# A change to a kernel

A Trainium2 kernel in Tile. Each change is traced through the code before it is run; then its result is given, and at the end why.

## The inputs

From the reference program:

~~~python
D_MODEL = 1024
BATCH = 1
SEQ = 512
DEPTH = 1
HEAD_DIM = 64
MIX_WIDTH = D_MODEL
N_GROUPS = 4
GROUP_WIDTH = MIX_WIDTH // N_GROUPS
HEADS_PER_GROUP = GROUP_WIDTH // HEAD_DIM
FOX_HEADS = HEADS_PER_GROUP
MOBA_HEADS = HEADS_PER_GROUP
SB_HEADS = HEADS_PER_GROUP
SWA_HEADS = HEADS_PER_GROUP
SWA_KV_HEADS = SWA_HEADS // 2
SWA_KV_WIDTH = SWA_KV_HEADS * HEAD_DIM
QUERY_BLOCK = 128
MOBA_BLOCK = 256
MOBA_TOPK = 3
MOBA_QUERY_CHUNK = 32
SWA_WINDOW = 128
NUM_BUCKETS = 32
REL_MAX_DISTANCE = 1024
RMS_EPS = 1e-6
FORGET_BIAS_INIT = 2.0
NEG_INF = -1e30
ATTN_SCALE = HEAD_DIM ** -0.5
SPLIT_SIZES = (
    GROUP_WIDTH, GROUP_WIDTH, GROUP_WIDTH, FOX_HEADS, GROUP_WIDTH,
    GROUP_WIDTH, GROUP_WIDTH, GROUP_WIDTH, GROUP_WIDTH,
    GROUP_WIDTH, GROUP_WIDTH, GROUP_WIDTH, GROUP_WIDTH,
    GROUP_WIDTH, SWA_KV_WIDTH, SWA_KV_WIDTH, GROUP_WIDTH,
)
IN_WIDTH = sum(SPLIT_SIZES)
kernel_name = 'hybrid_fox_moba_stickbreak_swa_block'
_drawn_inputs = setup_inputs
def setup_inputs(seed: int = 0) -> dict:
    key = jax.random.key(seed)
    ks = jax.random.split(key, 10)
    x = jax.random.normal(ks[0], (BATCH, SEQ, D_MODEL), jnp.float32)
    norm_gain = 1.0 + 0.02 * jax.random.normal(ks[1], (DEPTH, D_MODEL), jnp.float32)
    w_in = jax.random.normal(ks[2], (DEPTH, D_MODEL, IN_WIDTH), jnp.float32) * D_MODEL ** -0.5
    b_forget = FORGET_BIAS_INIT + 0.1 * jax.random.normal(ks[3], (DEPTH, FOX_HEADS), jnp.float32)
    fox_qk_gain = 1.0 + 0.02 * jax.random.normal(ks[4], (DEPTH, 2, HEAD_DIM), jnp.float32)
    moba_qk_gain = 1.0 + 0.02 * jax.random.normal(ks[5], (DEPTH, 2, HEAD_DIM), jnp.float32)
    swa_qk_gain = 1.0 + 0.02 * jax.random.normal(ks[6], (DEPTH, 2, HEAD_DIM), jnp.float32)
    sinks = 0.5 * jax.random.normal(ks[7], (DEPTH, SWA_HEADS), jnp.float32)
    w_out = jax.random.normal(ks[8], (DEPTH, MIX_WIDTH, D_MODEL), jnp.float32) * MIX_WIDTH ** -0.5
    rel_bias = 0.1 * jax.random.normal(ks[9], (NUM_BUCKETS, MOBA_HEADS + SWA_HEADS), jnp.float32)
    return {'x': x, 'norm_gain': norm_gain, 'w_in': w_in, 'b_forget': b_forget,
            'fox_qk_gain': fox_qk_gain, 'moba_qk_gain': moba_qk_gain, 'swa_qk_gain': swa_qk_gain,
            'sinks': sinks, 'w_out': w_out, 'rel_bias': rel_bias}
def setup_inputs(seed=0):
    import zlib
    import numpy as np
    out = dict(_drawn_inputs(seed))
    spreads = {}
    factors = {'norm_gain': 6.858,
     'b_forget': 6.71,
     'fox_qk_gain': 8.0,
     'moba_qk_gain': 8.0,
     'swa_qk_gain': 8.0,
     'sinks': 8.0,
     'rel_bias': 8.0}
    for name, (base, spread) in spreads.items():
        noise = np.random.default_rng([zlib.crc32(name.encode()), seed]).standard_normal(out[name].shape)
        drawn = base * np.exp(spread * noise) if base else spread * noise
        out[name] = __import__('jax').numpy.asarray(drawn.astype(out[name].dtype))
    for name, factor in factors.items():
        out[name] = (out[name] * factor).astype(out[name].dtype)
    return out
~~~

## The kernel

This version passes the check below. Parts that the changes do not touch are left out, as marked.

~~~python
from contextlib import ExitStack
import numpy as np
import concourse.bass as bass
import concourse.tile as tile
from concourse import mybir
from concourse.masks import make_identity
from concourse._compat import with_exitstack
F32 = mybir.dt.float32
F32R = mybir.dt.float32r
BF16 = mybir.dt.bfloat16
AF = mybir.ActivationFunctionType
ALU = mybir.AluOpType
AX = mybir.AxisListType
P = 128
T = 512
D = 1024
NT = T // P
NK = D // P
HD = 64
EPS = 1e-6
# ... lines 21 to 33 stand in the diff
WPRIO = 0
FQK, FVF, FG = 0, 512, 772
MQK, MV, MG = 1028, 1540, 1796
SQK, SV, SG = 2052, 2564, 2820
WQKV, WG = 3076, 3588
def _segoff(i):
    return sum(P * (NT - a) for a in range(i))
@with_exitstack
def block_kernel(ctx, tc, x, w_in, w_out, norm_gain, b_forget, fox_gain, moba_gain, swa_gain,
                 sinks, rel_ext, onehot, out):
    nc = tc.nc
    ctx.enter_context(nc.allow_non_contiguous_dma(reason="small vectors and bias bands"))
    slots = {}
    class Pool:
        def __init__(self, name, **kw):
            self.name = name
            self.pool = ctx.enter_context(tc.tile_pool(name=name, bufs=1, **kw))
        def tile(self, shape, dtype, tag, name, bufs=1):
            t = self.pool.tile(shape, dtype, tag=tag, name=name, bufs=bufs)
            slots[t.name] = (self.name + "." + tag, bufs, len(slots))
            return t
    pool = Pool
    cp = pool("const")
    wp = pool("w")
    sb = pool("sb")
    ps = pool("ps", space=bass.MemoryType.PSUM)
    dp = pool("dram", space=bass.MemoryType.DRAM)
    def pj(name):
        return ps.tile([P, 512], F32, tag="pj", name=name, bufs=NPJ)
    def sc(name):
        return ps.tile([P, 512], F32, tag="sc", name=name, bufs=NSC)
    def tp(name):
        return ps.tile([P, 512], F32, tag="tp", name=name, bufs=NTP)
    def pv(name):
        return ps.tile([P, 512], F32, tag="pv", name=name, bufs=1)
    def hi_copy(dst, src, scale=1.0):
        nc.scalar.activation(dst, src, AF.Copy if isinstance(scale, float) else AF.Identity,
                             scale=scale)
    def lo_part(dst, src, hi, scale=1.0):
        if isinstance(scale, float) and scale == 1.0:
            nc.vector.tensor_tensor(dst, src, hi.bitcast(F32), op=ALU.subtract)
        else:
# ... lines 76 to 87 stand in the diff
    nc.vector.memset(one, 1.0)
    class WSet:
        def __init__(self, name, c0, n):
            self.name, self.c0, self.n = name, c0, n
            self.kn = 2 if n > 300 else 4 if n == 256 else 3
            self.ks = [(k, min(k + self.kn, NK)) for k in range(0, NK, self.kn)]
            self.ch = {}
        def src(self, c):
            k0, k1 = self.ks[c]
            v = w_in[k0 * P:k1 * P, self.c0:self.c0 + self.n]
            return v.rearrange("(a p) n -> p a n", p=P), (k1 - k0, self.n)
        def get(self, k):
            c, kk = k // self.kn, k % self.kn
            return self.ch[c][0][:, kk, :], self.ch[c][1][:, kk, :]
    class OSet:
        name, ks = "o", [(k, k + 1) for k in range(NK)]
        ch = {}
        def src(self, c):
            r0 = erow[eorder[c][0]] + eorder[c][1] * P
            return w_out[r0:r0 + P, None, :].rearrange("p a n -> p a n"), (1, D)
# ... lines 108 to 110 left out
    order = [WSet("sv", SV, 256), WSet("sqk", SQK, 512), WSet("fqk", FQK, 512),
# ... lines 112 to 114 left out
    byname = {o.name: o for o in order}
    order = [byname[n] for n in ("sv sqk " + ORDER + " o").split()]
    sets = {s.name: s for s in order}
    chunks = [(s, c) for s in order for c in range(len(s.ks))]
    raws = {}
    wstate = {"raw": 0, "split": 0}
    def load_raw():
        n = wstate["raw"]
        if n == len(chunks):
            return
        wstate["raw"] += 1
        s, c = chunks[n]
# ... lines 127 to 133 stand in the diff
        if n == len(chunks):
            return
        wstate["split"] += 1
        s, c = chunks[n]
        with tc.high_priority(offset=WPRIO if n >= NW else 0):
            while wstate["raw"] < min(n + NRAW, len(chunks)):
                load_raw()
            rv = raws.pop((s.name, c))
            nn = rv.shape[2]
            if s is oset and c >= NW:
                big = sb.tile([P, 2, D], F32R, tag="xh" if c < NW + 2 else "xl", name=f"wo{c}",
                              bufs=2)
                hi, lo = big[:, 0, :], big[:, 1, :]
            else:
                hi = wp.tile([P, 1024], F32R, tag="wh", name=f"wh_{s.name}{c}", bufs=NW)
                lo = wp.tile([P, 1024], F32R, tag="wl", name=f"wl_{s.name}{c}", bufs=NW)
# ... lines 150 to 160 stand in the diff
        xt.append([])
        for h in range(2):
# ... lines 163 to 211 stand in the diff
        g = cp.tile([P, 2], F32, tag=f"g{name}", name=f"g{name}")
        for h in range(2):
            nc.sync.dma_start(g[h * 64:(h + 1) * 64, :], src.rearrange("a d -> d a"))
        nc.gpsimd.tensor_scalar(g[:, 0:1], g[:, 0:1], scale, None, op0=ALU.mult)
        return g
    bf = cp.tile([P, 4], F32, tag="bf", name="bf")
    nc.sync.dma_start(bf, b_forget.to_broadcast([P, 4]))
    sk = cp.tile([P, 4], F32, tag="sk", name="sk")
    nc.sync.dma_start(sk, sinks.to_broadcast([P, 4]))
    nsk = cp.tile([P, 4], F32, tag="nsk", name="nsk")
    nc.gpsimd.tensor_scalar(nsk, sk, -1.0, None, op0=ALU.mult)
    gain = {"f": col_gain(fox_gain, "f", HD ** -0.5), "m": col_gain(moba_gain, "m", HD ** -0.5),
            "w": col_gain(swa_gain, "w", HD ** -0.5)}
    def mm3(dst, ah, al, bh, bl, first, last):
        nc.tensor.matmul(dst, ah, bh, start=first, stop=False)
        nc.tensor.matmul(dst, ah, bl, start=False, stop=False)
        nc.tensor.matmul(dst, al, bh, start=False, stop=last)
    def proj(name, step, nsteps, natural):
        s = sets[name]
        a = pj(f"p_{name}{step}")
        if natural:
            a = a[:, :s.n]
        c = slice(step * P, (step + 1) * P)
        for k in range(NK):
            h, l = X(k)
            wh, wl = s.get(k)
            if natural:
                mm3(a, h[:, c], l[:, c], wh, wl, k == 0, k == NK - 1)
            else:
                mm3(a, wh[:, c], wl[:, c], h, l, k == 0, k == NK - 1)
            if step == nsteps - 1 and k + 1 in [e for _, e in s.ks]:
                advance()
        return a
    def qk_nat(g, t, a, nkv):
        nat = sb.tile([P, 512], F32, tag="nat", name=f"nat_{g}{t}", bufs=NNAT)
        nh = 4 + nkv
        av = a[:, :nh * 64].rearrange("p (h d) -> p h d", d=HD)
        sq = sb.tile([P, nh, HD], F32, tag="wk", name=f"sq_{g}{t}", bufs=3)
# ... lines 250 to 256 stand in the diff
        else:
            qv = nat[:, 0:256].rearrange("p (h d) -> p h d", d=HD)
            kv = nat[:, 256:512].rearrange("p (h r d) -> p h r d", r=2, d=HD)
            nc.vector.tensor_tensor(qv, av[:, :4], r[:, 0:4, None].to_broadcast([P, 4, HD]),
                                    op=ALU.mult)
            nc.vector.tensor_tensor(kv, av[:, 4:, None, :].to_broadcast([P, nkv, 2, HD]),
                                    r[:, 4:, None, None].to_broadcast([P, nkv, 2, HD]),
                                    op=ALU.mult)
        return nat
    def v_split(g, j, a, nkv):
        vt = sb.tile([P, 512], F32R, tag="v", name=f"v_{g}{j}", bufs=NV)
        if nkv == 4:
# ... lines 269 to 281 stand in the diff
        return s if isinstance(s, float) else s[rows]
    def q_pair(g, pr, pt):
        s = HD ** -0.5 if g == "s" else gain[g][:, 0:1]
        Q = []
        for h, (mine, other) in enumerate(((LO_, UP), (UP, LO_))):
            q = sb.tile([P, T], F32R, tag="qs", name=f"qs_{g}{pr}{h}", bufs=4)
            hi_copy(q[mine], pt[mine], sl(s, mine))
            lo_part(q[other], pt[mine], q[mine], sl(s, mine))
            Q.append(q)
        return Q
    def k_pair(g, pr, pt):
        s = 1.0 if g == "s" else gain[g][:, 1:2]
        kh = [sb.tile([P, T], F32R, tag="kh", name=f"kh_{g}{pr}{h}", bufs=4) for h in range(2)]
        kl = sb.tile([P, T], F32R, tag="kl", name=f"kl_{g}{pr}", bufs=2)
        hi_copy(kh[0], pt, s)
        lo_part(kl, pt, kh[0], s)
        hi_copy(kh[1][UP], pt[UP], sl(s, UP))
        hi_copy(kh[1][LO_], pt[UP], sl(s, UP))
        hi_copy(kh[0][UP], pt[LO_], sl(s, LO_))
        return [(kh[h], kl[r], r) for h, r in enumerate((LO_, UP))]
    def k_shared(g, kv, pt):
        s = gain[g][:, 1:2]
        kh = sb.tile([P, T], F32R, tag="kh", name=f"kh_{g}{kv}", bufs=4)
        kl = sb.tile([P, T], F32R, tag="kl", name=f"kl_{g}{kv}", bufs=2)
        hi_copy(kh, pt, s)
        lo_part(kl, pt, kh, s)
        return [(kh, kl[r], r) for r in (LO_, UP)]
    def qk_heads(g, src, nkv):
        if g == "s":
            return [(Q[h], K[h]) for Q, K in src for h in range(2)]
        res = []
        for pr in range(2):
            pt = []
            for c0, n in ((pr * P, "q"), (256 + pr * P, "k")):
                a = tp(f"{n}T_{g}{pr}")
                for t in range(NT):
                    nc.tensor.transpose(a[:, t * P:(t + 1) * P], src[t][:, c0:c0 + P], ident)
                pt.append(a)
            Q = q_pair(g, pr, pt[0])
            K = (k_pair if nkv == 4 else k_shared)(g, pr, pt[1])
# ... lines 322 to 325 left out
    def finish_head(g, h, pt_, V, vcol):
        acc = pv(f"o_{g}{h}")
        js = list(range(NT - 1, -1, -1))
        for n, j in enumerate(js):
            th, tl, (i0, i1) = pt_[j]
            lhs = V[j][:, vcol:vcol + 128]
            dst = acc[:, i0 * P:i1 * P]
            nc.tensor.matmul(dst, lhs, th, start=(n == 0), stop=False, skip_group_check=True)
            nc.tensor.matmul(dst, lhs, tl, start=False, stop=(n == len(js) - 1),
                             skip_group_check=True)
        return acc
    def out_half(g, h, acc):
        if h % 2 == 0:
            held[g, h // 2] = sb.tile([P, T], F32, tag="yh", name=f"oc_{g}{h // 2}", bufs=9)
        oc = held[g, h // 2]
        main, low = (slice(0, 64), slice(64, 128)) if h % 2 == 0 else (slice(64, 128),
                                                                       slice(0, 64))
# ... lines 343 to 360 left out
    def pt_tiles(g, h, pm, blocks):
        res = {}
        for j in range(NT - 1, -1, -1):
            isee = [i for i in range(j + 1) if j - i < blocks[i][1]]
            n = len(isee) * P
            pt = tp(f"pT_{g}{h}{j}")[:, :n]
# ... lines 367 to 371 left out
            hi_copy(th, pt)
            lo_part(tl, pt, th)
            res[j] = (th, tl, (isee[0], isee[-1] + 1))
            yield res
    def softmax_head(g, h, Q, K, V, vcol, bias, nblk):
        pm = sb.tile([P, 1280], F32, tag="pm", name=f"pm_{g}{h}", bufs=2)
        off, blocks = 0, {}
        for i in range(NT):
            w = nblk(i)
            n = w * P
            blocks[i] = (off, w)
            s = scores(g, h, i, n, Q, K)
            seg = pm[:, off:off + n]
            nm = cp.tile([P, 1], F32, tag="nm", name=f"nm_{g}{h}{i}", bufs=4)
            sm = cp.tile([P, 1], F32, tag="sm", name=f"sm_{g}{h}{i}", bufs=4)
            init = nsk[:, h:h + 1] if g == "w" else 3.0e38
            nc.vector.tensor_tensor_reduce(seg, s, bias(i, n), scale=-1.0, scalar=init,
                                           op0=ALU.add, op1=ALU.min, accum_out=nm)
            nc.scalar.activation(seg, seg, AF.Exp, scale=-1.0, bias=nm, accum_out=sm)
            if g == "w":
                es = cp.tile([P, 1], F32, tag="es", name=f"es_{g}{h}{i}", bufs=2)
                nc.scalar.activation(es, sk[:, h:h + 1], AF.Exp, bias=nm)
                nc.vector.tensor_tensor(sm, sm, es, op=ALU.add)
            nc.vector.reciprocal(sm, sm)
            nc.vector.tensor_scalar(seg, seg, sm, None, op0=ALU.mult)
            off += n
            yield
        for res in pt_tiles(g, h, pm, blocks):
            yield
        out_half(g, h, finish_head(g, h, res, V, vcol))
        yield
    def sb_head(g, h, Q, K, V, vcol):
        pm = sb.tile([P, 1280], F32, tag="pm", name=f"pm_{g}{h}", bufs=2)
        blocks = {}
        for i in range(NT):
            n = (NT - i) * P
            off = _segoff(i)
            blocks[i] = (off, NT - i)
            z = scores(g, h, i, n, Q, K)
            seg = pm[:, off:off + n]
            l = sb.tile([P, T], F32, tag="wk", name=f"l_{h}{i}", bufs=3)[:, :n]
            nc.scalar.activation(l, z, AF.Abs)
            nc.scalar.activation(l, l, AF.Exp, scale=-1.0)
            nc.scalar.activation(l, l, AF.Ln, bias=one)
            nc.vector.scalar_tensor_tensor(l, z, 0.0, l, op0=ALU.max, op1=ALU.add)
            nc.gpsimd.affine_select(l[:, :P], l[:, :P], pattern=[[1, P]], base=-1,
                                    channel_multiplier=-1, compare_op=ALU.is_ge, fill=0.0)
            nc.vector.tensor_tensor_scan(seg, l, l, 0.0, ALU.add, ALU.bypass)
            nc.vector.tensor_tensor(seg, z, seg, op=ALU.subtract)
            nc.gpsimd.affine_select(seg[:, :P], seg[:, :P], pattern=[[1, P]], base=-1,
                                    channel_multiplier=-1, compare_op=ALU.is_ge, fill=NEG)
            nc.scalar.activation(seg, seg, AF.Exp)
            yield
        for res in pt_tiles(g, h, pm, blocks):
            yield
        out_half(g, h, finish_head(g, h, res, V, vcol))
        yield
    held = {}
    done_pairs = []
    def attention(g, nats, V, nkv):
        if g == "f":
            yield from fox_prep()
        for h, (Q, K) in enumerate(qk_heads(g, nats, nkv)):
            if nkv == 4:
                vcol = h * 128
            else:
                vcol = (h // 2) * 192 + (h % 2) * 64
            if g == "s":
                yield from sb_head(g, h, Q, K, V, vcol)
            else:
                if g == "f":
                    fox_bias(h)
                    bias = lambda i, n, h=h: fxb[h, i][:, :n]
                    nblk = lambda i: NT - i
                elif g == "m":
                    load_band("m", h, T, "band", 2)
                    bias = lambda i, n, h=h: band["m", h][:, :n]
                    nblk = lambda i: NT - i
                else:
                    load_band("w", h, 256, "band", 2)
                    bias = lambda i, n, h=h: band["w", h][:, :n]
                    nblk = lambda i: min(2, NT - i)
                yield from softmax_head(g, h, Q, K, V, vcol, bias, nblk)
            if h % 2 == 1:
                if g == "w":
                    pair_out(g, h // 2, held[g, h // 2])
                else:
                    done_pairs.append((g, h // 2))
                yield
    fsp = cp.tile([P, NT, 4], F32, tag="fsp", name="fsp")
    scol = cp.tile([P, NT, 4], F32, tag="scol", name="scol")
    fxb = {}
    fbc = {}
    def fox_prep():
        v = cp.tile([P, NT, 4], F32, tag="fv", name="fv")
        nc.vector.tensor_tensor(v, fsp, bf[:, None, :].to_broadcast([P, NT, 4]), op=ALU.add)
        nc.vector.tensor_scalar(v, v, -1.0, None, op0=ALU.mult)
        l = cp.tile([P, NT, 4], F32, tag="fl", name="fl")
        nc.scalar.activation(l, v, AF.Abs)
        nc.scalar.activation(l, l, AF.Exp, scale=-1.0)
        nc.scalar.activation(l, l, AF.Ln, bias=one)
        nc.vector.scalar_tensor_tensor(v, v, 0.0, l, op0=ALU.max, op1=ALU.add)
        pt = tp("fT")
        for t in range(NT):
            nc.tensor.transpose(pt[:4, t * P:(t + 1) * P], v[:, t, :], ident)
        row = sb.tile([4, T], F32, tag="lc", name="frow")
        nc.vector.tensor_copy(row, pt[:4, :])
        S = sb.tile([4, T], F32, tag="fxb0", name="fS")
        nc.vector.memset(S[:, 0:1], 0.0)
        nc.vector.tensor_tensor_scan(S[:, 1:T], row[:, 0:T - 1], row[:, 0:T - 1], 0.0, ALU.add,
                                     ALU.bypass)
        sd = dp.tile([4, T], F32, tag="sd", name="sd")
        nc.sync.dma_start(sd, S)
        fbc["sd"] = sd
        pt = tp("fTc")
        for t in range(NT):
            nc.tensor.transpose(pt[:, t * 4:(t + 1) * 4], S[:, t * P:(t + 1) * P], ident[:4, :4])
        nc.vector.tensor_copy(scol, pt[:, :16].rearrange("p (t h) -> p t h", h=4))
        yield
    def fox_bias(h):
        bc = sb.tile([P, T], F32, tag="band", name=f"fbc{h}", bufs=2)
        nc.sync.dma_start(bc, fbc["sd"][h:h + 1, :].to_broadcast([P, T]))
        for i in range(NT):
            n = (NT - i) * P
            b = sb.tile([P, n], F32, tag=f"fxb{i}", name=f"fxb{h}{i}", bufs=1)
            nc.gpsimd.tensor_scalar(b, bc[:, i * P:], -1.0, scol[:, i, h:h + 1],
                                    op0=ALU.mult, op1=ALU.add)
# ... lines 499 to 504 left out
    def rel_rows():
        re = cp.tile([34, 8], F32, tag="re", name="re")
        nc.sync.dma_start(re, rel_ext)
        oh = sb.tile([34, LSIZE], F32, tag="pm", name="oh", bufs=2)
        nc.sync.dma_start(oh, onehot)
        row = sb.tile([8, LSIZE], F32, tag="pm", name="relrow", bufs=2)
        for c0, c1 in ((0, 512), (512, LSIZE)):
            a = sc(f"rel{c0}")
            nc.tensor.matmul(a[:8, :c1 - c0], re, oh[:, c0:c1], start=True, stop=True)
            nc.vector.tensor_copy(row[:, c0:c1], a[:8, :c1 - c0])
        for h0, g, n in ((0, "m", LSIZE), (4, "w", 384)):
            nc.scalar.dma_start(rd[g], row[h0:h0 + 4, None, :n].to_broadcast([4, P, n]))
    def load_band(g, h, n, tag, bufs=1):
        b = sb.tile([P, n], F32, tag=tag, name=f"band_{g}{h}", bufs=bufs)
        ap = rd[g][:, :, :]
        w = rd[g].shape[2]
        nc.sync.dma_start(b, bass.AP(ap.tensor, ap.offset + h * P * w + 127,
# ... lines 522 to 524 left out
    def out_tile(t, half, ns, name):
        a = pj(f"{name}{t}{half}")
        c = slice(half * 512, (half + 1) * 512)
        r = slice(t * P, (t + 1) * P)
        for m, n in enumerate(ns):
            yh, yl = ytile[eorder[n]]
            wh, wl = (v[:, 0, :] for v in oset.ch[n])
            mm3(a, yh[:, r], yl[:, r], wh[:, c], wl[:, c], m == 0, m == len(ns) - 1)
        return a
    def qk_steps(g, name, nkv, nats):
        for t in range(NT):
            nats.append(qk_nat(g, t, proj(name, t, NT, True), nkv))
            yield
    def v_steps(g, name, V):
# ... lines 539 to 559 stand in the diff
        tc.add_manual_dep(getattr(i, "ins", i), getattr(j, "ins", j).name,
                          mybir.DependencyInfo(mybir.DependencyClass.NoSync,
                                               mybir.DependencyReason.DATA), reason="table")
    def weave(a, b, na, nb):
        done = 0
        for i in range(na):
            next(a, None)
            want = (i + 1) * nb // na
            while done < want:
                next(b, None)
                done += 1
        for _ in a:
            pass
        for _ in b:
            pass
    def chain(*its):
        for it in its:
            yield from it
    rel_rows()
    nats = {g: [] for g in "sfmw"}
    V = {g: [] for g in "sfmw"}
# ... lines 581 to 588 stand in the diff
    state = {"credit": 0.0, "queue": ["s", "f", "m", "w"], "ready": {"s"}}
    def attend(units):
        state["credit"] += units * RATE
        while state["queue"] and state["queue"][0] in state["ready"] and state["credit"] >= 1:
            try:
                next(att[state["queue"][0]])
                state["credit"] -= 1
            except StopIteration:
                state["queue"].pop(0)
        state["credit"] = min(state["credit"], 1.0)
    def y_some():
        for e in eorder[:6]:
            if e in done_pairs and e not in ytile and state.get("silu"):
                pair_out(*e, held[e])
    def w_steps():
        for t in range(NT):
            a = proj("wqkv", t, NT, True)
            nats["w"].append(qk_nat("w", t, a, 2))
            V["w"].append(v_split("w", t, a[:, 384:512], 2))
            yield
    gs = {}
    for n in ORDER.split():
        if n[1:] == "g":
            for e in range(2):
                gate_step(n[0], e)
                attend(1.0)
            if len(gates) == 8:
                silu_all()
                state["silu"] = True
                y_some()
        else:
            g = n[0]
            st = {"qk": lambda: qk_steps(g, n, 4, nats[g]), "v": lambda: v_steps(g, n, V[g]),
                  "vf": lambda: v_steps(g, n, V[g]), "qkv": w_steps}[n[1:]]
            for _ in st():
                attend(1.0 if "qk" in n else 0.5)
                y_some()
            if "v" in n:
                state["ready"].add(g)
    while state["queue"][0] != "w":
        attend(1)
        y_some()
    while wstate["split"] < len(chunks):
        advance()
    for t in range(NT):
        xr = wp.tile([P, D], F32, tag="raw", name=f"xr{t}", bufs=NRAW)
        nc.sync.dma_start(xr, x[t * P:(t + 1) * P, :])
        for half in range(2):
            a = out_tile(t, half, range(6), "o1")
            c = slice(half * 512, (half + 1) * 512)
            if t < 2:
                if not xres:
                    big = sb.tile([P, 4, 512], F32, tag="xl", name="part", bufs=2)
                part = big[:, 2 * t + half, :]
            else:
                part = sb.tile([P, 512], F32, tag="nat", name=f"part{t}{half}", bufs=NNAT)
            nc.vector.tensor_tensor(part, a, xr[:, c], op=ALU.add)
            xres[t, half] = part
            attend(OUTU)
            y_some()
    while state["queue"]:
        attend(1)
    for t in range(NT):
        for half in range(2):
            a = out_tile(t, half, range(6, 8), "o2")
            c = slice(half * 512, (half + 1) * 512)
            o = xres[t, half]
# ... lines 656 to 663 stand in the diff
    bucket = np.searchsorted(np.array(bounds), np.clip(dist, 0, T - 1), side="right") - 1
    oh = np.zeros((34, LSIZE), np.float32)
    oh[bucket, np.arange(LSIZE)] = dist >= 0
    oh[32] = np.where(dist >= 0, 0.0, NEG)
    oh[33] = np.where((dist >= 0) & (dist < 128), 0.0, NEG)
    return oh
def kernel(**inputs):
    import concourse.bacc as bacc
    from concourse.bass_utils import run_bass_kernel_spmd as run
    f = lambda n: np.asarray(inputs[n], dtype=np.float32)
    pick = np.zeros((2, 8), np.float32)
    pick[0, :4] = 1.0
    pick[1, 4:] = 1.0
    arrays = {
        "x": np.ascontiguousarray(f("x")[0, ::-1]),
        "w_in": f("w_in")[0],
        "w_out": f("w_out")[0],
        "norm_gain": f("norm_gain"),
# ... lines 682 to 686 left out
        "rel_ext": np.concatenate([f("rel_bias"), pick]),
        "onehot": _onehot(),
    }
    arrays = {k: np.ascontiguousarray(v) for k, v in arrays.items()}
    nc = bacc.Bacc("TRN2", target_bir_lowering=False, num_devices=1)
    args = [nc.dram_tensor("in_" + k, v.shape, F32, kind="ExternalInput").ap()
            for k, v in arrays.items()]
    args.append(nc.dram_tensor("out_0", (T, D), F32, kind="ExternalOutput").ap())
    with tile.TileContext(nc) as tc:
        block_kernel(tc, *args)
    r = run(nc, [{"in_" + k: v for k, v in arrays.items()}], core_ids=[0])
    return np.ascontiguousarray(r.results[0]["out_0"][::-1])[None]
~~~

## The check

Each version is built for the chip and then run in the instruction-level simulator with its race detector on. The run must end, and the outputs must be finite and agree with the reference within bounds. A version can fail by a data race, a semaphore race, a deadlock, NaN or inf, wrong values, a read of memory that it has not written, or a refusal by the build. The simulator fills memory that was never written with NaN and refuses most reads of bytes that still belong to an earlier tile. Tile gives a tile its slot at its first write; tiles of one tag take their slots in the order in which the code first writes them, while other ready work may be reordered; a deadlock over slots is found when the kernel is built.

## Change 1, to the kernel above

~~~diff
--- before.py
+++ after.py
@@ -21,13 +21,14 @@
 NEG = -1e30
 LSIZE = 640
 NRAW = 3
+CUT = 2
 NPJ = 3
 NSC = 2
 NTP = 2
 NW = 5
 NV = 8
 RATE = 6.0
-POOLLO = lambda n: False
+POOLLO = lambda n: True
 OUTU = 1.0
 ORDER = "fqk fvf sg fg mqk mv mg wg wqkv"
 NNAT = 4
@@ -76,12 +77,10 @@
             nc.vector.scalar_tensor_tensor(dst, src, scale, hi.bitcast(F32), op0=ALU.mult,
                                            op1=ALU.subtract)
     nc.scalar.preload_act_table_set("natural_log_exp_and_others")
-    grow = sb.tile([1, D], F32, tag="pm", name="grow", bufs=2)
-    nc.sync.dma_start(grow, norm_gain)
+    grow = cp.tile([NK, P], F32, tag="grow", name="grow")
+    nc.sync.dma_start(grow, norm_gain.rearrange("a (k p) -> (a k) p", p=P))
     ident = cp.tile([P, P], F32, tag="ident", name="ident")
     make_identity(nc, ident)
-    ones = cp.tile([1, P], F32, tag="ones", name="ones")
-    nc.vector.memset(ones, 1.0)
     eps = cp.tile([P, 1], F32, tag="eps", name="eps")
     nc.vector.memset(eps, EPS)
     one = cp.tile([P, 1], F32, tag="one", name="one")
@@ -127,7 +126,9 @@
         src, (ka, nn) = s.src(c)
         raw = wp.tile([P, 1024], F32, tag="raw", name=f"raw_{s.name}{c}", bufs=NRAW)
         rv = raw[:, :ka * nn].rearrange("p (a b) -> p a b", b=nn)
-        nc.sync.dma_start(rv, src)
+        cut = CUT if n < 2 else 1
+        for a0 in range(0, ka, ka // cut):
+            nc.sync.dma_start(rv[:, a0:a0 + ka // cut], src[:, a0:a0 + ka // cut])
         raws[s.name, c] = rv
     def advance():
         n = wstate["split"]
@@ -150,11 +151,16 @@
             w = rv.shape[1] * nn
             hv = hi[:, :w].rearrange("p (a b) -> p a b", b=nn)
             lv = lo[:, :w].rearrange("p (a b) -> p a b", b=nn)
-            hi_copy(hv, rv)
-            if POOLLO(n):
-                nc.gpsimd.tensor_tensor(lv, rv, hv.bitcast(F32), op=ALU.subtract)
-            else:
-                lo_part(lv, rv, hv)
+            ka = rv.shape[1]
+            cut = CUT if n < 2 else 1
+            for a0 in range(0, ka, ka // cut):
+                a = slice(a0, a0 + ka // cut)
+                hi_copy(hv[:, a], rv[:, a])
+                if POOLLO(n):
+                    nc.gpsimd.tensor_tensor(lv[:, a], rv[:, a], hv[:, a].bitcast(F32),
+                                            op=ALU.subtract)
+                else:
+                    lo_part(lv[:, a], rv[:, a], hv[:, a])
             s.ch[c] = (hv, lv)
     xt = []
     for t in range(NT):
@@ -163,49 +169,64 @@
             a = sb.tile([P, 512], F32, tag="gy", name=f"x{t}{h}", bufs=8)
             nc.sync.dma_start(a, x[t * P:(t + 1) * P, h * 512:(h + 1) * 512])
             xt[t].append(a)
-        if t == 0:
-            load_raw()
-            load_raw()
+            if t == 0:
+                load_raw()
     while wstate["raw"] < NRAW:
         load_raw()
-    gb = [sc(f"gb{h}") for h in range(2)]
-    for h in range(2):
-        nc.tensor.matmul(gb[h], ones, grow[:, h * 512:(h + 1) * 512], start=True, stop=True)
-    def rsqrt(ms, scale, shape, name):
+    gcol = cp.tile([P, NK], F32, tag="gcol", name="gcol")
+    pt = tp("gT")
+    nc.tensor.transpose(pt[:, :NK], grow, ident[:NK, :NK])
+    nc.vector.tensor_copy(gcol, pt[:, :NK])
+    def rsqrt(ms, scale, add, shape, name):
         r0 = cp.tile(shape, F32, tag="rs0" + str(shape[1]), name=f"r0{name}", bufs=2)
         m = cp.tile(shape, F32, tag="rsm" + str(shape[1]), name=f"rm{name}", bufs=2)
         u = cp.tile(shape, F32, tag="rsu" + str(shape[1]), name=f"ru{name}", bufs=2)
-        nc.scalar.activation(r0, ms, AF.Ln, scale=scale, bias=eps)
-        nc.vector.tensor_scalar(m, ms, scale, EPS, op0=ALU.mult, op1=ALU.add)
+        nc.vector.tensor_scalar(m, ms, scale, add, op0=ALU.mult, op1=ALU.add)
+        nc.scalar.activation(r0, m, AF.Ln)
         nc.scalar.activation(r0, r0, AF.Exp, scale=-0.5)
         nc.vector.scalar_tensor_tensor(u, r0, -0.5, r0, op0=ALU.mult, op1=ALU.mult)
         nc.vector.tensor_tensor(u, u, m, op=ALU.mult)
-        nc.vector.scalar_tensor_tensor(r0, u, 1.5, r0, op0=ALU.add, op1=ALU.mult)
-        return r0
+        return r0, u, m
+    def newton(dst, r0, u):
+        nc.vector.scalar_tensor_tensor(dst, u, 1.5, r0, op0=ALU.add, op1=ALU.mult)
+    rx = cp.tile([P, NT], F32, tag="rx", name="rx")
+    ex = cp.tile([P, NT], F32, tag="ex", name="ex")
     xh = [sb.tile([P, 4, T], F32R, tag="xh", name=f"xh{i}", bufs=2) for i in range(2)]
     xl = [sb.tile([P, 4, T], F32R, tag="xl", name=f"xl{i}", bufs=2) for i in range(2)]
-    for t in range(NT):
+    def x_norm(t):
         ms = cp.tile([P, 2], F32, tag="xms", name=f"xms{t}", bufs=2)
         for h in range(2):
             junk = sb.tile([P, 512], F32, tag="wk", name=f"xj{t}{h}", bufs=3)
             nc.scalar.activation(junk, xt[t][h], AF.Square, accum_out=ms[:, h:h + 1])
         nc.vector.tensor_tensor(ms[:, 0:1], ms[:, 0:1], ms[:, 1:2], op=ALU.add)
-        ms = ms[:, 0:1]
-        r = rsqrt(ms, 1.0 / D, [P, 1], f"x{t}")
+        r0, u, m = rsqrt(ms[:, 0:1], 1.0 / D, EPS, [P, 1], f"x{t}")
+        newton(rx[:, t:t + 1], r0, u)
+        nc.vector.tensor_scalar(ex[:, t:t + 1], m, EPS, None, op0=ALU.mult)
+    for t in range(NT):
         for h in range(2):
             xs = xt[t][h]
-            nc.vector.scalar_tensor_tensor(xs, xs, r, gb[h], op0=ALU.mult, op1=ALU.mult)
             pt = tp(f"xT{t}{h}")
             for k in range(4):
                 nc.tensor.transpose(pt[:, k * P:(k + 1) * P],
                                     xs[:, k * P:(k + 1) * P], ident)
-            pv3 = pt.rearrange("p (k c) -> p k c", c=P)
-            hv = xh[h][:, :, t * P:(t + 1) * P]
-            hi_copy(hv, pv3)
-            lo_part(xl[h][:, :, t * P:(t + 1) * P], pv3, hv)
-        if t == 0:
-            for _ in range(NW):
+            for k in range(4):
+                pk = pt[:, k * P:(k + 1) * P]
+                hv = xh[h][:, k, t * P:(t + 1) * P]
+                g = gcol[:, 4 * h + k:4 * h + k + 1]
+                hi_copy(hv, pk, g)
+                lo_part(xl[h][:, k, t * P:(t + 1) * P], pk, hv, g)
+            if t == 0:
                 advance()
+        x_norm(t)
+    while wstate["split"] < NW:
+        advance()
+    rrow = cp.tile([P, T], F32, tag="rrow", name="rrow")
+    def r_row():
+        pt = tp("rT")
+        for t in range(NT):
+            nc.tensor.matmul(pt[:, t * P:(t + 1) * P], rx[:, t:t + 1].to_broadcast([P, P]), ident,
+                             start=True, stop=True)
+        nc.vector.tensor_copy(rrow, pt)
     def X(k):
         return xh[k // 4][:, k % 4, :], xl[k // 4][:, k % 4, :]
     def col_gain(src, name, scale):
@@ -250,7 +271,8 @@
         nc.scalar.activation(sq, av, AF.Square)
         ms = cp.tile([P, nh], F32, tag="qms", name=f"qms_{g}{t}", bufs=2)
         nc.vector.tensor_reduce(ms, sq, axis=AX.X, op=ALU.add)
-        r = rsqrt(ms, 1.0 / HD, [P, nh], f"{g}{t}")
+        r, u, _ = rsqrt(ms, 1.0 / HD, ex[:, t:t + 1], [P, nh], f"{g}{t}")
+        newton(r, r, u)
         if nkv == 4:
             nv = nat[:, :512].rearrange("p (h d) -> p h d", d=HD)
             nc.vector.tensor_tensor(nv, av, r[:, :, None].to_broadcast([P, 8, HD]), op=ALU.mult)
@@ -269,13 +291,14 @@
             o = vt.rearrange("p (a s d) -> p a s d", s=4, d=HD)
             src = a.rearrange("p (a s d) -> p a s d", s=2, d=HD)
             hv, lv = o[:, :, 0:4:3, :], o[:, :, 1:3, :]
-            hi_copy(hv, src)
-            lo_part(lv, src, hv)
+            hi_copy(hv, src, rx[:, j:j + 1])
+            lo_part(lv, src, hv, rx[:, j:j + 1])
         else:
             o = vt[:, :384].rearrange("p (a s d) -> p a s d", s=3, d=HD)
             src = a.rearrange("p (a d) -> p a d", d=HD)
-            hi_copy(o[:, :, 0:3:2, :], src[:, :, None, :].to_broadcast([P, 2, 2, HD]))
-            lo_part(o[:, :, 1, :], src, o[:, :, 0, :])
+            r = rx[:, j:j + 1]
+            hi_copy(o[:, :, 0:3:2, :], src[:, :, None, :].to_broadcast([P, 2, 2, HD]), r)
+            lo_part(o[:, :, 1, :], src, o[:, :, 0, :], r)
         return vt
     LO_, UP = slice(0, 64), slice(64, 128)
     def sl(s, rows):
@@ -539,21 +562,22 @@
         for t in range(NT):
             a = proj(name, t, NT, True)
             if g == "f":
-                nc.vector.tensor_copy(fsp[:, t, :], a[:, 256:260])
+                nc.vector.tensor_scalar(fsp[:, t, :], a[:, 256:260], rx[:, t:t + 1], None,
+                                        op0=ALU.mult)
             V.append(v_split(g, t, a[:, :256], 4))
             yield
-    evac = []
     def gate_step(g, e):
         a = proj(g + "g", e, 2, False)
         gt = sb.tile([P, T], F32, tag="gy", name=f"gate_{g}{e}", bufs=8)
-        evac.append(nc.scalar.activation(gt, a, AF.Copy))
+        nc.vector.tensor_tensor(gt, a, rrow, op=ALU.mult)
         gates[g, e] = gt
     def silu_all():
         with tc.high_priority(offset=100000):
-            last = evac[-1]
+            last = None
             for e in gates:
                 i = nc.scalar.activation(gates[e], gates[e], AF.Silu)
-                after(i, last)
+                if last is not None:
+                    after(i, last)
                 last = i
             after(nc.scalar.preload_act_table_set("natural_log_exp_and_others"), last)
     def after(i, j):
@@ -581,8 +605,11 @@
     spair = [[], []]
     for _ in v_steps("s", "sv", V["s"]):
         pass
+    r_row()
     for e in range(4):
-        a = proj("sqk", e, 4, False)
+        p = proj("sqk", e, 4, False)
+        a = sb.tile([P, T], F32, tag="wk", name=f"sqk{e}", bufs=3)
+        nc.vector.tensor_tensor(a, p, rrow, op=ALU.mult)
         spair[e % 2].append((q_pair if e < 2 else k_pair)("s", e % 2, a))
     att = {"s": attention("s", spair, V["s"], 4), "f": attention("f", nats["f"], V["f"], 4),
            "m": attention("m", nats["m"], V["m"], 4), "w": attention("w", nats["w"], V["w"], 2)}
@@ -656,8 +683,182 @@
             nc.vector.tensor_tensor(o, a, o, op=ALU.add)
             nc.sync.dma_start(out[t * P:(t + 1) * P, c], o)
     order_engines(tc, slots)
+_LAT = {("Activation", "Activation"): 143, ("Activation", "DVE"): 145, ("Activation", "PE"): 217,
+        ("Activation", "Pool"): 170, ("DVE", "Activation"): 128, ("DVE", "DVE"): 127,
+        ("DVE", "PE"): 202, ("DVE", "Pool"): 155, ("PE", "Activation"): 197, ("PE", "DVE"): 196,
+        ("PE", "PE"): 0, ("Pool", "Activation"): 80, ("Pool", "DVE"): 84, ("Pool", "Pool"): 88,
+        ("Pool", "PE"): 150}
+class _Access:
+    def __init__(self, ap, slots):
+        ten = ap.tensor
+        dims = [tuple(d) for d in ap.ap]
+        self.name = ten.name
+        self.tag, self.bufs, self.born = slots.get(ten.name, ("dram", 0, 0))
+        self.psum = self.tag.startswith("ps.")
+        self.dram = self.tag.startswith("dram")
+        self.parts = dims[0][1]
+        self.cols = int(np.prod([c for _, c in dims[1:]]))
+        if self.dram:
+            self.p0, self.p1, self.runs = 0, 1, [(0, 1 << 40)]
+        else:
+            self.p0, f0 = divmod(ap.offset, int(np.prod(list(ten.shape)[1:])))
+            self.p1 = self.p0 + self.parts
+            steps = [d for d in dims[1:] if d[0]]
+            n = steps.pop()[1] if steps and steps[-1][0] == 1 else 1
+            at = [f0]
+            for s, c in steps:
+                at = [b + s * j for b in at for j in range(c)]
+            self.runs = [(b, b + n) for b in at]
+    def meets(self, o):
+        return (self.p0 < o.p1 and o.p0 < self.p1
+                and any(a < d and c < b for a, b in self.runs for c, d in o.runs))
+class _Step:
+    def __init__(self, k, ins, slots):
+        self.k, self.ins = k, ins
+        self.eng = str(ins.engine).split(".")[-1]
+        self.kind = type(ins).__name__[4:]
+        self.func = str(getattr(ins, "func", "")).split(".")[-1]
+        get = lambda l: [_Access(a.bass_ap, slots) for a in l or ()
+                         if getattr(a, "bass_ap", None) is not None]
+        self.reads, self.writes = get(ins.ins), get(ins.outs)
+        self.ends = set()
+        self.starts = set()
+        self.extra = 0
+    def cost(self):
+        n = self.writes[0].cols if self.writes else 1
+        if self.eng == "PE":
+            if "float32r" in str(self.ins.ins[0].dtype):
+                return n / 2.4 + 2.5
+            return (2 if any("ident" in a.name for a in self.reads) else 4) * n / 2.4 + 2.5
+        if self.kind == "DMACopy":
+            return 1040 if self.eng == "Pool" else 60
+        if self.eng == "Activation":
+            if self.kind == "LoadActFuncSet":
+                return 1283
+            return (n * 0.8333 + (51 if self.reads[0].psum else 94) + self.extra
+                    + 93 * (len(self.reads) - 1) + 94 * (len(self.writes) - 1))
+        if self.eng == "DVE":
+            m = max([n] + [a.cols for a in self.reads])
+            if self.kind == "Reciprocal":
+                return 75
+            if self.kind == "TensorScalarPtr":
+                if len(self.reads) == 3:
+                    return m * 1.0417 + 130
+                if (m > 16 and len(self.reads) == 2 and self.reads[1].cols == 1
+                        and not any(a.psum for a in self.reads)):
+                    return m * 0.52 + 130
+            return m * 1.0417 + 69
+        if self.eng == "Pool":
+            if self.kind == "TensorTensor":
+                return n * 2.08 + 158
+            if self.kind == "TensorScalarAffineSelect":
+                return n * 0.83 + 138
+            return n * 0.833 + (244 if len(self.reads) > 1 else 142)
+        return 50
+def _steps(nc, slots):
+    steps = []
+    for ins in nc.cur_f.blocks[-1].instructions:
+        kind = type(ins).__name__
+        if not kind.startswith("BassTile") and kind != "InstRegisterMove":
+            steps.append(_Step(len(steps), ins, slots))
+    seen, users = {}, {}
+    for s in steps:
+        both = [(False, a) for a in s.reads] + [(True, a) for a in s.writes]
+        for wr, a in both:
+            for o, owr, b in seen.get(a.name, ()):
+                if a.psum and o.eng != s.eng or (wr or owr) and a.meets(b):
+                    s.ends.add(o.k)
+        for wr, a in both:
+            seen.setdefault(a.name, []).append((s, wr, a))
+            if a.bufs:
+                users.setdefault((a.tag, a.born), []).append((s.k, a.bufs, a.psum))
+    tags = {}
+    for (tag, born), u in sorted(users.items()):
+        tags.setdefault(tag, []).append(u)
+        by = {}
+        for k in sorted({k for k, _, _ in u}):
+            by.setdefault(steps[k].eng, []).append(k)
+        for l in by.values():
+            for p, q in zip(l, l[1:]):
+                if u[0][2]:
+                    steps[q].ends.add(p)
+                else:
+                    steps[l[-1]].ends.add(p)
+    for us in tags.values():
+        for p, q in zip(us, us[1:]):
+            p, q = min(p)[0], min(q)[0]
+            if p != q:
+                steps[q].starts.add(p)
+        bufs = us[0][0][1]
+        for old, new in zip(us, us[bufs:]):
+            olds = {k for k, _, _ in old}
+            for k in {k for k, _, _ in new}:
+                steps[k].ends |= olds - {k}
+    silu = load = None
+    plain = []
+    for s in steps:
+        if s.eng != "Activation":
+            continue
+        if s.kind == "LoadActFuncSet":
+            if silu is not None:
+                s.ends.add(silu.k)
+            load, plain = s, []
+        elif s.func == "Silu":
+            if silu is None:
+                s.extra = 1283
+                s.ends |= set(plain)
+            else:
+                s.ends.add(silu.k)
+            silu = s
+        elif s.func in ("Exp", "Ln"):
+            if load is not None:
+                s.ends.add(load.k)
+            plain.append(s.k)
+    return steps
 def order_engines(tc, slots):
-    pass
+    steps = _steps(tc.nc, slots)
+    after = [[] for _ in steps]
+    behind = [[] for _ in steps]
+    open_ = [0] * len(steps)
+    ready = [0.0] * len(steps)
+    for s in steps:
+        for k in s.ends:
+            after[k].append(s.k)
+        s.starts -= s.ends
+        for k in s.starts:
+            behind[k].append(s.k)
+        open_[s.k] = len(s.ends) + len(s.starts)
+    free, can, queue = {}, {}, 0.0
+    last = {}
+    for s in steps:
+        free[s.eng] = 0.0
+        can.setdefault(s.eng, [])
+        if not open_[s.k]:
+            can[s.eng].append(s.k)
+    info = mybir.DependencyInfo(mybir.DependencyClass.NoSync, mybir.DependencyReason.DATA)
+    for _ in steps:
+        t, k = min((max(free[e], ready[k]), k) for e in can for k in can[e])
+        s = steps[k]
+        can[s.eng].remove(k)
+        if s.eng in last:
+            tc.add_manual_dep(s.ins, last[s.eng].ins.name, info, reason="order")
+        last[s.eng] = s
+        src, end = s.eng, t + s.cost()
+        free[s.eng] = end
+        if s.kind == "DMACopy":
+            big = max(a.cols * a.parts for a in s.reads + s.writes)
+            queue = max(t + (1400 if s.eng == "Pool" else 1550), queue) + big * 4 / 360.0
+            src, end = "DMA", queue
+        def release(ks, at, wait):
+            for n in ks:
+                e = steps[n].eng
+                d = 0 if not wait else 900 if src == "DMA" else _LAT.get((src, e), 150)
+                ready[n] = max(ready[n], at + d)
+                open_[n] -= 1
+                if not open_[n]:
+                    can[e].append(n)
+        release(after[k], end, True)
+        release(behind[k], t, False)
 def _onehot():
     bounds = list(range(17)) + [21, 27, 35, 46, 59, 77, 99, 128, 166, 216, 280, 363, 470]
     dist = np.arange(LSIZE) - 127
~~~

### Trace

1. The diff, hunk by hunk.
 - Constants: `CUT = 2`, and `POOLLO` is now true, so weight low parts move to GpSimd.
 - Prologue: `grow` becomes a [8,128] const tile and leaves tag "pm"; `ones` goes.
 - `load_raw`/`advance`: chunks 0 and 1 are cut in two along dim 1.
 - x section: `gb` (two "sc" banks) goes. `gcol`, `rx`, `ex`, `rrow`, `x_norm` and `r_row` arrive, the last using tag "tp". `rsqrt` returns a triple. Gain is applied after the transposes.
 - `qk_nat`: eps is `ex[:, t:t+1]`. `v_split`: scale `rx[:, j:j+1]`.
 - `fsp` and the gates are scaled; `evac` goes.
 - sqk: the PSUM result passes through a "wk" tile.
 - `order_engines`: a model of the program that adds NoSync edges per engine.

2. Cuts. Chunks 0 and 1 are sv: n=256, `kn`=4, chunks (0,4) and (4,8). With ka=4 and cut=2, a0 is 0 then 2, slices 0:2 and 2:4, the whole tile. Later chunks have cut=1 and one trip 0:ka, including ka=1 for oset. `hi_copy(hv[:, a], rv[:, a])` precedes the subtract on the same slice, so each read byte is written.

3. GpSimd subtract. Operands `rv`, `hv`, `lv` are all SBUF, which the engine reaches; PSUM is not involved. It writes an F32R tile as the VectorE form did. Every matmul reading `lv` gets Tile's dependency through the tile.

4. Start-up counts. In the x loads, two `load_raw()` calls run at t=0 and the `while` brings raw to 3. In the transposes, t=0 advances twice (h=0,1), then `while wstate["split"] < NW` brings it to 5. `wh`/`wl` have 5 slots, so nothing here waits for a projection.

5. Gain. `norm_gain.rearrange("a (k p) -> (a k) p")` puts gain[128k+p] at [k,p]. `nc.tensor.transpose(pt[:, :NK], grow, ident[:NK, :NK])` gives [128,8]. Half h, block k is channel block 4h+k, which matches `gcol[:, 4 * h + k:...]`. `hi_copy` takes the AP scale through Identity, and `lo_part` multiplies by the same scale before subtracting. All eight columns are written by the copy before use.

6. Is the row scale restored everywhere? With u = x·gain unscaled and r = rsqrt(mean+EPS), every projection is short by factor r per token. sv, fvf, mv and wqkv go through `v_split` with rx. Forget columns use `tensor_scalar(... rx ...)` before the bias. Gates and sqk have tokens on the free dimension and multiply by `rrow`. fqk, mqk and the q/k columns of wqkv are normalised: r·a/sqrt(r²s+EPS) = a/sqrt(s+EPS/r²), and EPS/r² = EPS·m, precisely `ex`. So the algebra closes for every set in `ORDER` plus sv and sqk.

7. `rsqrt`: m = ms·scale+add, then Ln, Exp(-0.5·), u = -0.5·r0²·m, and Newton gives (u+1.5)·r0. `newton(r, r, u)` is elementwise in place. An immediate with a pointer scalar is the operand form `fox_bias` already uses. `m` lives in a two-slot tag and is read for `ex` immediately.

8. `r_row`: lhsT[k,m] = rx[k,t] by a zero step, rhs = ident, so out[m,n] = rx[n,t]. Four 128-column matmuls, each start and stop, fill one 512-column bank. Each start clears bits over the bank but no group accumulates later, so the data stay. `rx` is complete, since `x_norm(0..3)` ran earlier in program order.

9. `v_split` with a pointer scale: `lo_part` changes from `tensor_tensor` to `scalar_tensor_tensor`. For nkv=4 the hi view `o[:, :, 0:4:3, :]` has steps 256, 192, 1 with counts 2, 2, 64: three free dimensions. Can this instruction carry them? The Trainium skill states three 3-D patterns for the plain two-tensor form, and does not give the layout of the scalar form. No printed line uses the scalar form at three free dimensions, so this stays open as a build risk. In the other branch two dimensions suffice.

10. sqk through "wk" (3 slots): four tiles, each consumed by `q_pair` or `k_pair` right away. `scalar_tensor_tensor(q[other], pt[mine], q[mine])` now has two SBUF inputs, but both start at `mine`, so the two-quadrant hang condition does not arise. Slot reuse after the third needs only finished readers.

11. Silu. Removing `evac` drops the edge from the last ScalarE evacuation. Each Silu still reads a gate tile that VectorE wrote, so data are ordered by tile. Table order is carried by `s.ends |= set(plain)` for the first Silu, `after(i, last)` between Silus, and the load after the last; later Exp/Ln wait on the load.

12. `order_engines`: could its edges deadlock? It repeatedly takes a step whose `ends` and `starts` are met, so the engine orders are one topological order. Conflicting accesses on one name become edges; PSUM tiles get cross-engine edges for any pair and a chain per engine; each new tile waits for all users of the tile `bufs` earlier, and first uses follow tile order. If tile() order differed from first-write order, trouble could follow. Checks: `kh[0]`, `kl`, `kh[1]` are written in order within each tag; the xh and xl pairs are written h=0 then h=1; pj and tp tiles are written before the next of the tag is made; pm tiles belong to one head at a time. The edge direction `add_manual_dep(s.ins, last...)` matches `after(i, j)`.

13. Could the model miss an edge that Tile has? `meets` compares exact runs, so a coarser overlap test in Tile might add edges between interleaved columns. The strided hi/lo pieces of `vt` have a true read dependency anyway. Tile's test is not printed; no printed pair is reversed by it.

14. Tags vacated: "pm" now starts with `oh`, "sc" with `rel`. The x tiles in "gy" are no longer overwritten in place, and gates 8 to 15 wait for transposes and Squares of their slot's predecessor. Space grows by about 2.1 KiB (`rrow` 2048 bytes plus small columns); the full total cannot be formed because tiles in left-out lines are missing.

15. Weighing: the arithmetic closes in step 6 and the order is acyclic by construction in step 12. The riskiest new access is the whole-row read of `rx` in `r_row`, closed by `x_norm(t)` running for all four t before it. The open points are the three-dimensional scalar form, space, and a hidden edge against the model; none is shown to fail. The forecast is a pass, with a build refusal or deadlock as the main alternatives.

Verdict before the run: it passes the check (chance of passing: 75 in 100).

### Result

The version was refused by the build.

~~~text
AssertionError: scalar_tensor_tensor: in1 lowers to [[512, 128], [256, 2], [192, 2], [1, 64]], which has 3 free dimensions of more than one element; the compiler back end takes at most two besides the partition dimension (contiguous dimensions merge: slice or rearrange the operand so that they do, or issue one scalar_tensor_tensor per outer index) (the compiler back end: "ScalarTensorTensor instruction requires 2D or 3D inputs")
  line 606, in block_kernel: for _ in v_steps("s", "sv", V["s"]):
  line 567, in v_steps: V.append(v_split(g, t, a[:, :256], 4))
  line 295, in v_split: lo_part(lv, src, hv, rx[:, j:j + 1])
  line 77, in lo_part: nc.vector.scalar_tensor_tensor(dst, src, scale, hi.bitcast(F32), op0=ALU.mult,
~~~

## Trying a fix

Step 9 left this open: the message's in1 is `hv`, `[256, 2], [192, 2], [1, 64]`, three free dimensions where two are allowed. The rx scale in `v_split` sent it to `scalar_tensor_tensor`. Issue one per outer index, leaving `[192, 2], [1, 64]`; the else branch and other printed calls fit.

~~~diff
--- before.py
+++ after.py
@@ -293,5 +293,6 @@
             hv, lv = o[:, :, 0:4:3, :], o[:, :, 1:3, :]
             hi_copy(hv, src, rx[:, j:j + 1])
-            lo_part(lv, src, hv, rx[:, j:j + 1])
+            for b in range(2):
+                lo_part(lv[:, b], src[:, b], hv[:, b], rx[:, j:j + 1])
         else:
             o = vt[:, :384].rearrange("p (a s d) -> p a s d", s=3, d=HD)
~~~

The two calls cover both outer indices of `lv`, write the same bytes as before, and give `in1` two free dimensions. No tile or space is added; one VectorE instruction more per four-head value tile enters the order model. The build stopped before `r_row`, the scaled gates and `order_engines`, so their operand forms, the space total and a slot deadlock remain untested. A pass is the likelier outcome. Chance of passing: 77 in 100.

The patched version passed the check.

The run confirms the cause and the cure: the build accepts the split call, and the check passes, though the patched version was not run on a chip. The same elements are written by two VectorE instructions instead of one on each four-head value tile; no part of the change is given up. The passing run also covers `r_row`, the space total and `order_engines`. No other printed place needs mending.

## Why change 1 failed

The deciding rule, at most two free dimensions of more than one element besides the partition for `scalar_tensor_tensor`, comes from the message and is counted after contiguous dimensions merge. Before the change `scale` kept its default 1.0, so `lo_part` took its `tensor_tensor` branch, which passed with this same view of `vt`.

On a chip. The build refuses this version, so no program exists and nothing reaches a chip.

The trace in hindsight. Step 9 reached the place and counted the view correctly, then left it as "this stays open as a build risk". Step 15 named the read of `rx` in `r_row` as the riskiest new access and listed this one among the open points, with "none is shown to fail".

A forecast of a pass needed an operand accepted by `tensor_tensor` to be accepted by another instruction as well. Step 9 noted both the switch of instruction and the lack of a printed precedent for it. Whether the shape is legal on the first `v_split` call does not depend on the schedule, so it belonged first in the ranking. The step also did not merge the other operands, which would have isolated in1: `lv` keeps two free dimensions and `src` is one run.

Step 7 is loose: `fox_bias` issues its immediate-with-pointer form on GpSimd, so it is no precedent for VectorE. The patched version shows that the VectorE form is accepted too.

The failing build stopped in `v_split`, before `order_engines` was called at the end of `block_kernel`. The patched version reached it and passed, so the space and hidden-edge worries of step 15 did not come true there.

To carry over. When a scale changes from a float to a pointer and a helper thereby switches from `tensor_tensor` to `scalar_tensor_tensor`, merge each operand's free dimensions where they are contiguous and count those left that have more than one element: at most two may remain besides the partition.
